# A change to a kernel

A Trainium2 kernel in raw Bass. Each change is traced through the code before it is run; then its result is given, and at the end why.

## The inputs

From the reference program:

~~~python
D_MODEL = 1024
BATCH = 1
SEQ = 256
DEPTH = 2
CHUNK = 64
EPS = 1e-6
N_A = DEPTH // 2
N_B = DEPTH - N_A
A_CHUNK = 128
A_DFF = 2 * D_MODEL
A_GROUPS = 8
A_GROUP_DIM = A_DFF // A_GROUPS
B_HEADS = 16
B_HEAD_DIM = D_MODEL // B_HEADS
N_LEFT_CHUNKS = 8
BAND = (N_LEFT_CHUNKS + 1) * CHUNK
MAX_REL = 256
ATTN_SCALE = B_HEAD_DIM ** -0.5
NEG_INF = -1e30
FFN_HIDDEN = -(-8 * D_MODEL // (3 * 256)) * 256
DEPTH_2 = 1
MEM_LEN = 256
HEAD_DIM = 64
NSA_HEADS = 8
NSA_KV_HEADS = 2
NSA_GROUP = NSA_HEADS // NSA_KV_HEADS
SB_HEADS = 8
MIX_WIDTH = (NSA_HEADS + SB_HEADS) * HEAD_DIM
CMP_LEN = 32
CMP_STRIDE = 16
CMP_HIDDEN = 256
SEL_BLOCK = 64
SEL_TOPK = 16
WINDOW = 512
Q_BLOCK = 128
ROT_DIM = HEAD_DIM // 4
ROPE_THETA = 500000.0
MEM_HEADS = 4
D_FF = 2816
NORM_EPS = 1e-6
NEG = -1e30
FORCE_SCORE = 1e4
KV_W = NSA_KV_HEADS * HEAD_DIM
IN_COLS = sum(IN_SPLITS)
_drawn_inputs = setup_inputs
def setup_inputs(seed=0):
    out = dict(first_inputs(seed))
    for name, value in second_inputs(seed + 1).items():
        if name != "x":
            out[name + "_2"] = value
    return out
def setup_inputs(seed=0):
    import zlib
    import numpy as np
    out = dict(_drawn_inputs(seed))
    spreads = {}
    factors = {'a_sgu_norm': 5.47,
     'kv_norm': 8.0,
     'b_norm': 8.0,
     'b_rel_bias': 5.303,
     'ffn_norm': 2.988,
     'nsa_q_norm_2': 8.0,
     'nsa_kc_norm_2': 8.0,
     'nsa_ks_norm_2': 8.0,
     'nsa_kw_norm_2': 8.0,
     'cmp_pos_k_2': 8.0,
     'cmp_pos_v_2': 3.128,
     'mem_x_norm_2': 8.0,
     'mem_kv_norm_2': 8.0,
     'mem_q_norm_2': 8.0,
     'mem_k_norm_2': 8.0,
     'ffn2_norm_2': 3.257}
    for name, (base, spread) in spreads.items():
        noise = np.random.default_rng([zlib.crc32(name.encode()), seed]).standard_normal(out[name].shape)
        drawn = base * np.exp(spread * noise) if base else spread * noise
        out[name] = __import__('jax').numpy.asarray(drawn.astype(out[name].dtype))
    for name, factor in factors.items():
        out[name] = (out[name] * factor).astype(out[name].dtype)
    return out
~~~

## The kernel

This version passes the check below. Parts that the changes do not touch are left out, as marked.

~~~python
from contextlib import ExitStack
import numpy as np
import concourse.bass as bass
from concourse import mybir
P = 128
F32 = mybir.dt.float32
F32R = mybir.dt.float32r
I32 = mybir.dt.int32
ALU = mybir.AluOpType
ACT = mybir.ActivationFunctionType
AX_X = mybir.AxisListType.X
TOK = 256
TT = TOK // P
D = 1024
KD = D // P
HEAD = 64
SCALE = HEAD ** -0.5
EPS = 1e-6
NEG = -1e30
A_DFF = 2048
A_GROUPS = 8
FFN = 2816
FFN_BLK = 256
FFN_NB = FFN // FFN_BLK
FFN_KT = FFN // P
B_HEADS = 16
IN_COLS = 2840
MIX_HEADS = 8
MEM_HEADS = 4
N_CMP = 15
CMP_HID = 256
ROT = 16
THETA = 500000.0
MEM_AT = 5
UNIT = 2048
RING = 4
RAW = 3
BLK = 512
(G_A, G_FFN0, G_KV, G_B, G_FFN1, G_MEMKV, G_FINAL, G_FFN2, G_MIX, G_MEMX, G_FFN3) = range(11)
GAINS = [("a_norm", 0), ("ffn_norm", 0), ("kv_norm", 0), ("b_norm", 0), ("ffn_norm", D), ("mem_kv_norm_2", 0),
         ("final_norm", 0), ("ffn1_norm_2", 0), ("mix_norm_2", 0), ("mem_x_norm_2", 0), ("ffn2_norm_2", 0)]
(R_A, R_FFN0, R_KV, R_FFN1, R_MEM, R_FINAL, R_FFN2, R_MIX, R_MEMX, R_FFN3) = range(10)
R_GATE = 15
SQUARES = ([(r, t) for r in range(5) for t in range(2)] + [(5, 0), (6, 0), (5, 1), (6, 1)]
           + [(r, t) for r in range(7, 10) for t in range(2)])
RSQRTS = SQUARES[:2] + [(R_GATE, 0)] + SQUARES[2:]
Z_Q, Z_KC, Z_VC, Z_KS, Z_VS, Z_KW, Z_VW, Z_G, Z_SQ, Z_SK, Z_SV = (
    0, 512, 640, 768, 896, 1024, 1152, 1280, 1304, 1816, 2328)
TWO_PI = 2.0 * np.pi
PI_A = 6.28125
PI_B = float(np.float32(np.round((TWO_PI - PI_A) * 2.0 ** 20) / 2.0 ** 20))
PI_C = float(TWO_PI - PI_A - PI_B)
ROUND = 1.5 * 2.0 ** 23
PI_MAX = 3.1415925
def build(nc, ins, out):
    units = []
    def part(w, r0, kt, c0, n):
        return w[r0:r0 + kt * P, c0:c0 + n].rearrange("(k p) n -> p k n", p=P)
    def by_columns(w, n_cols, start=0):
        first = len(units)
        for c0 in list(range(start, n_cols, BLK)) + list(range(0, start, BLK)):
            n = min(BLK, n_cols - c0)
            for k0 in range(0, KD, 4):
                units.append((4, n, [(0, part(w, k0 * P, 4, c0, n))]))
        return first
    def by_rows(w, rows):
        first = len(units)
        for k0 in range(0, rows // P, 2):
            units.append((2, D, [(0, part(w, k0 * P, 2, 0, D))]))
        return first
    def gate_up(wg, wu, u_off):
        first = len(units)
        for b in range(FFN_NB):
            for k0 in range(0, KD, 4):
                units.append((4, BLK, [(0, part(wg, k0 * P, 4, b * FFN_BLK, FFN_BLK)),
                                       (FFN_BLK, part(wu, k0 * P, 4, u_off + b * FFN_BLK, FFN_BLK))]))
        return first
    def narrow(w):
        units.append((8, 256, [(0, part(w, 0, 8, 0, 256))]))
        return len(units) - 1
    def ffn_units(wg, wu, u_off, wd):
        g = gate_up(wg, wu, u_off)
        return g, by_rows(wd, FFN)
    U_WIN = by_columns(ins["a_w_in"], 2 * A_DFF, A_DFF)
    U_WOUT = by_rows(ins["a_w_out"], A_DFF)
    U_FFN = [ffn_units(ins["ffn_w_gate_up"][0], ins["ffn_w_gate_up"][0], FFN, ins["ffn_w_down"][0])]
    U_KV = by_columns(ins["w_kv"], 2 * D)
    U_Q = by_columns(ins["b_w_q"], D)
    U_O = by_rows(ins["b_w_o"], D)
    U_FFN.append(ffn_units(ins["ffn_w_gate_up"][1], ins["ffn_w_gate_up"][1], FFN, ins["ffn_w_down"][1]))
    U_FFN.append(ffn_units(ins["ffn1_wg_2"], ins["ffn1_wu_2"], 0, ins["ffn1_wd_2"]))
    U_MIN = by_columns(ins["w_in_2"], IN_COLS)
    U_CMP = len(units)
# ... lines 94 to 96 left out
    U_MKV = narrow(ins["mem_wk_2"])
    narrow(ins["mem_wv_2"])
    U_MOUT = by_rows(ins["w_out_2"], D)
    U_MQ = narrow(ins["mem_wq_2"])
    U_MEMO = by_rows(ins["mem_wo_2"], MEM_HEADS * HEAD)
    U_FFN.append(ffn_units(ins["ffn2_wg_2"], ins["ffn2_wu_2"], 0, ins["ffn2_wd_2"]))
    N_UNITS = len(units)
    arrived = []
    count = [0] * RAW
    for u, (_, _, parts) in enumerate(units):
# ... lines 107 to 111 left out
    def blocks(k):
        c_at[0] += k
        return c_at[0] - k
    def banks(k):
        n_at[0] += k
        return n_at[0] - k
    def splits(k):
        m_at[0] += k
        return banks(k), m_at[0] - k
    def ffn_numbers(with_memory=False):
        tr = splits(4)
        c = blocks(FFN_NB)
        t, between = [], []
        for b in range(FFN_NB):
            if with_memory and b in (MEM_AT, MEM_AT + 1):
                n, m = splits(2)
                between.append((n - 2 * len(between), m - 2 * len(between)))
            t.append(splits(1))
        return dict(norm=tr, c=c, tr=t, cd=blocks(2), mem=between)
    def attention_order(n, ahead=1):
        order = [("S", i) for i in range(ahead)]
        for i in range(n):
            if i + ahead < n:
                order.append(("S", i + ahead))
            order.append(("P", i))
        return order
    def banks_list(n):
        return list(range(banks(n), n_at[0]))
    T_NORM_A = splits(4)
    C_WIN = blocks(8)
    MIX_ORDER = []
# ... lines 143 to 147 left out
    N_MIX = banks(16)
    M_MIX = m_at[0]
    m_at[0] += 8
    C_WOUT = blocks(2)
    F = [ffn_numbers()]
    T_KV = splits(4)
    T_Q = splits(4)
    C_KV = blocks(4)
    N_KT = banks(4)
    C_Q = blocks(2)
    N_QT = banks(4)
    N_ATT1 = banks_list(24)
    K_ATT1 = 0
    T_O = splits(4)
    C_O = blocks(2)
    F.append(ffn_numbers(True))
    T_MEM = F[1]["mem"]
    F.append(ffn_numbers())
    T_MIX2 = splits(4)
    C_MIN = blocks(6)
    N_CSEL = banks(1)
    N_CHID = banks(1)
    N_STQ = banks(4)
    N_HEADS = banks(3)
    N_CHT = banks(1)
    C_MKV = blocks(1)
    N_SB = banks_list(2)
    N_CKV = banks(2)
    N_SB += banks_list(2)
    N_CKT = banks(1)
    N_SB += banks_list(2)
    N_CS = banks(2)
    N_SB += banks_list(2)
    N_CP = banks(1)
    N_SB += banks_list(2)
    N_CO = banks(2)
    N_SB += banks_list(2)
    N_SW = banks_list(24)
    K_SW = 12
    T_MO = splits(4)
    C_MO = blocks(2)
    T_MX = splits(4)
    C_MQ = blocks(1)
    N_MQT = banks(2)
    N_MATT = banks_list(8)
    K_MATT = 24
    T_MEMO = splits(1)
    C_MEMO = blocks(2)
    F.append(ffn_numbers())
    with ExitStack() as ctx:
        def sb(name, shape, dt=F32, where=ctx):
            return where.enter_context(nc.sbuf_tensor(name, shape, dt))
        def sem(name):
            return ctx.enter_context(nc.semaphore(name))
        acc = [ctx.enter_context(nc.psum_tensor(f"acc{i}", [P, BLK], F32)) for i in range(4)]
        tb = [ctx.enter_context(nc.psum_tensor(f"turn{i}", [P, BLK], F32)) for i in range(4)]
# ... lines 204 to 206 left out
        xt = [sb("xt0", [P, 2, KD, TOK], F32R)]
# ... lines 208 to 215 left out
        X = sb("X", [P, TT, D])
# ... lines 217 to 221 left out
        earlier = sb("earlier", [P, TOK])
# ... lines 223 to 261 left out
            work = sb("work", [P, 3072], where=s)
# ... lines 263 to 276 left out
            hss = sb("hss", [P, 32], where=s)
            hrs = sb("hrs", [P, 32], where=s)
# ... lines 279 to 302 left out
        cmp_g = work[:, 2048:3072].rearrange("p (c l n) -> p c l n", c=2, l=16)
        sc2 = work[:, 0:1024].rearrange("p (b n) -> p b n", b=2)
# ... lines 305 to 313 left out
        s_lo = sem("weights_low")
        s_used = sem("weights_used")
# ... lines 316 to 321 left out
        s_tfree = sem("bank_read")
# ... lines 323 to 345 left out
        s_hn = sem("heads_ready")
        s_hsq = sem("head_squares")
        s_hrs = sem("head_rstd")
        s_cg = sem("cmp_inputs")
        s_chi = sem("cmp_high")
        s_clo = sem("cmp_low")
        s_chid = sem("cmp_hidden")
        s_ckn = sem("cmp_key_normed")
        s_cmx = sem("cmp_shifted")
        s_cexp = sem("cmp_exp")
        s_cp = sem("cmp_probs")
        s_sig = sem("sigmoids")
        s_a = sem("stick_weights")
        s_sbpv = sem("stick_pv")
        s_sbo = sem("stick_out")
        s_mq = sem("mem_q_ready")
        s_dch = sem("vector_chain")
        s_pch = sem("pool_chain")
        s_out = sem("stored")
        def xt_hl(buf):
            return lambda hl, k: xt[buf][:, hl, k, :]
        def uvt(hl, k):
            return xt[k // KD][:, hl, k % KD, :]
        def ht_hl(hl, k):
            return ht[:, hl, k, :]
        def norms_at(g):
            return g if g <= G_FINAL else g - 1
        def xt_rows(buf, hl, t, q):
            return xt[buf][:, hl, 4 * q:4 * q + 4, t * P:(t + 1) * P]
        def pair(src, hl, k):
            first = src(hl, k)
            return bass.AP(first.tensor, first.offset, [list(first.ap[0]), [1, BLK]])
        def rev(ap, n):
            return bass.AP(ap.tensor, ap.offset + n - 1, [list(x) for x in ap.ap[:-1]] + [[-1, n]])
        def spread(ap, dims):
            return bass.AP(ap.tensor, ap.offset, [list(ap.ap[0])] + dims)
        def items_of(tiles, causal_tiles=True, which=0):
            found = []
            for t in range(TT):
                nk = P * (t + 1) if causal_tiles else TOK
                nh = BLK // nk
                for half in range(2):
                    for j0 in range(0, tiles, nh):
                        found.append((t, half, nk, list(range(j0, j0 + nh)), which))
            return found
        ITEMS1 = items_of(8)
        ITEMS2 = items_of(4)
        ITEMS_SW = ITEMS2 + items_of(4, which=1)
# ... lines 394 to 396 left out
        def _(sp):
            for t in range(TT):
                sp.dma_start(X[:, t, :], ins["x"][0, t * P:(t + 1) * P, :]).then_inc(s_x[t], 16)
            for u, (kt, n, parts) in enumerate(units):
                if u >= RAW:
                    sp.wait_ge(s_lo, u - RAW + 1)
                slot = raw[:, u % RAW, 0:kt * n].rearrange("p (k n) -> p k n", k=kt)
                for c0, src in parts:
# ... lines 405 to 414 left out
        def _(pool):
            chain = [0]
            def link(i):
                chain[0] += 1
                i.then_inc(s_pch, 1)
                pool.wait_ge(s_pch, chain[0])
            def across(src, n):
                return bass.AP(src.tensor, src.offset, [[0, P], [1, n]])
            def load_gain(g):
                if g >= 2:
                    used = g - 2
                    if used == G_FINAL:
                        pool.wait_ge(s_xs, 2)
                    else:
                        pool.wait_ge(s_xn, 2 * norms_at(used) + 2)
                name, first = GAINS[g]
                src = bass.AP(ins[name].tensor, first, [[0, P], [1, D]])
                pool.dma_start(gain_rows[:, g % 2, :], src).then_inc(s_gain[g % 2], 16)
# ... lines 433 to 445 left out
            def rsqrt_of(dst, src, n, width, ready, value, done):
                pool.wait_ge(ready, value)
                link(nc.gpsimd.tensor_scalar(src, src, 1.0 / width, EPS, ALU.mult, ALU.add))
                nc.gpsimd.tensor_tensor(dst, src, halfpow[0:src.shape[0], 0:n], ALU.pow).then_inc(done, 1)
                finished[done] = finished.get(done, 0) + 1
                pool.wait_ge(done, finished[done])
            rows_at = [0]
            def row_rsqrts(n):
                for _ in range(n):
                    r, t = RSQRTS[rows_at[0]]
                    rows_at[0] += 1
                    if r == R_GATE:
                        rsqrt_of(rstd[:, r, :], ss[:, r, :], TT, A_DFF, s_vstat, 1, s_rstd)
                    else:
                        rsqrt_of(rstd[:, r, t:t + 1], ss[:, r, t:t + 1], 1, D, s_stat, SQUARES.index((r, t)) + 1, s_rstd)
            row_rsqrts(2)
            for dst, src in loads:
                pool.dma_start(dst, src).then_inc(s_const, 16)
            load_gain(G_FFN0)
            pool.wait_ge(s_const, 48)
            nc.gpsimd.memset(w_sp[HEAD:P, :, 0:HEAD], 0.0).then_inc(s_built, 1)
            pool.wait_ge(s_built, 3)
            link(nc.gpsimd.memset(causal[:], 0.0))
            link(nc.gpsimd.affine_select(out=causal[:], in_=causal[:], compare_op=ALU.is_ge, fill=NEG, base=P,
# ... lines 470 to 484 left out
            nc.gpsimd.affine_select(out=heads_of[:], in_=heads_of[:], compare_op=ALU.is_ge, fill=0.0, base=15,
                                    pattern=[[16, 8]], channel_multiplier=-1).then_inc(s_built, 1)
            pool.wait_ge(s_built, 4)
            row_rsqrts(3)
            load_gain(G_KV)
            row_rsqrts(2)
            load_gain(G_B)
            pool.wait_ge(s_read, F[0]["cd"] + 2)
            table = ins["b_rel_bias"]
            pool.dma_start(rel[:], bass.AP(table.tensor, 2 * TOK + 1 - 384, [[1, P], [2 * TOK + 1, B_HEADS], [1, TOK]])
                           ).then_inc(s_stage, 16)
            pool.wait_ge(s_stage, 16)
            nc.gpsimd.memset(rel[0:HEAD, :, 0:HEAD], NEG).then_inc(s_rel, 1)
            pool.wait_ge(s_rel, 1)
            load_gain(G_FFN1)
            row_rsqrts(2)
            load_gain(G_MEMKV)
            pool.wait_ge(s_tfree, F[1]["norm"][0] + 4)
            pool.dma_start(xn[:], ins["mem_2"][0].rearrange("(t p) d -> p t d", p=P)).then_inc(s_meml, 16)
            for i, name in enumerate(("mem_q_norm_2", "mem_k_norm_2")):
                pool.dma_start(mgain[:, i], across(ins[name], HEAD)).then_inc(s_meml, 16)
            row_rsqrts(2)
            load_gain(G_FINAL)
# ... lines 508 to 511 left out
            load_gain(G_MEMX)
            pool.wait_ge(s_read, F[2]["cd"] + 2)
            for i, v in enumerate(THETA ** (-np.arange(0, ROT, 2, dtype=np.float32) / np.float32(ROT))):
                link(nc.gpsimd.memset(freq[:, i:i + 1], float(np.float32(v))))
            link(nc.gpsimd.memset(posi[:], 0))
            for i, name in enumerate(("nsa_q_norm_2", "nsa_ks_norm_2", "nsa_kw_norm_2", "nsa_kc_norm_2")):
                pool.dma_start(gain12[:, i, :], across(ins[name], HEAD)).then_inc(s_mixl, 16)
            for i, x in enumerate("kv"):
                pool.dma_start(pe_t[:, i, :], ins[f"cmp_pos_{x}_t"]).then_inc(s_mixl, 16)
                pool.dma_start(w2[:, i], ins[f"cmp_w2_{x}_2"].rearrange("(m p) d -> p m d", p=P)).then_inc(s_mixl, 16)
            pool.dma_start(posi[:, 0:TT], ins["positions_t"]).then_inc(s_mixl, 16)
            for g in range(2):
                pool.dma_start(posi[16 * g:16 * g + N_CMP, 2:3], ins["positions_ends_t"]).then_inc(s_mixl, 16)
            rsqrt_of(hrs[:, 0:24], hss[:, 0:24], 24, HEAD, s_hsq, 1, s_hrs)
            rsqrt_of(hrs[0:32, 24:25], hss[0:32, 24:25], 1, HEAD, s_hsq, 2, s_hrs)
            row_rsqrts(2)
            load_gain(G_FFN3)
            rsqrt_of(mrs[:], mss[:], 16, HEAD, s_hsq, 3, s_hrs)
            row_rsqrts(2)
        @block.scalar
        def _(act):
            done = [0]
            def split_to(n):
                for u in range(done[0], min(n, N_UNITS)):
                    kt, w, _ = units[u]
                    act.wait_ge(s_loaded[u % RAW], arrived[u])
                    if u >= RING:
                        act.wait_ge(s_used, u - RING + 1)
                    nc.scalar.activation(w_hi[:, u % RING, 0:kt * w], raw[:, u % RAW, 0:kt * w],
                                         ACT.Copy).then_inc(s_hi, 1)
                done[0] = max(done[0], n)
            def squares(r, t, src, ready, value, plain=None):
                act.wait_ge(ready, value)
                at = SQUARES.index((r, t))
                if at:
                    act.wait_ge(s_stat, at)
                nc.scalar.activation(xn[:, t, :] if plain is None else plain, src[:, t, :], ACT.Square,
                                     accum_out=ss[:, r, t:t + 1]).then_inc(s_stat, 1)
            def high(n, dst):
                act.wait_ge(s_turned, n + 1)
                src = tb[n % 4][:]
                if len(dst.shape) == 3:
                    src = src.rearrange("p (k n) -> p k n", k=dst.shape[1])
                nc.scalar.activation(dst, src, ACT.Copy).then_inc(s_thi, 1)
            def high_rows(tr, buf, t):
                for q in range(2):
                    high(tr[0] + 2 * t + q, xt_rows(buf, 0, t, q))
            def norm_stage(r, w, c, tr, u_next, between=(2, 3, 4)):
                squares(r, 0, X, s_row, w + 1)
                split_to(u_next + between[0])
                high_rows(tr, 0, 0)
                split_to(u_next + between[1])
                squares(r, 1, X, s_read, c + 2)
                split_to(u_next + between[2])
                high_rows(tr, 0, 1)
            def ffn(f):
                u0, c0, tr = U_FFN[f][0], F[f]["c"], F[f]["tr"]
                for b in range(FFN_NB):
                    act.wait_ge(s_used, u0 + 2 * b + 2)
                    if b >= 2:
                        act.wait_ge(s_read, c0 + b - 1)
# ... lines 573 to 586 left out
            def softmax(items, k0, scores, negmax, sums, weights_at={}):
                for i, (t, half, nk, js, which) in enumerate(items):
                    if i in weights_at:
                        split_to(weights_at[i])
                    act.wait_ge(s_max, k0 + i + 1)
                    for e, j in enumerate(js):
                        seg = scores[:, i % scores.shape[1], e * nk:(e + 1) * nk]
                        last = nc.scalar.activation(seg, seg, ACT.Exp, bias=negmax[:, i, e:e + 1],
                                                    accum_out=sums(t, j, half, which))
                    last.then_inc(s_exp, 1)
# ... lines 597 to 604 left out
            for b in range(8):
                act.wait_ge(s_used, U_WIN + 2 * b + 2)
                for t in range(TT):
                    last = nc.scalar.activation(uv[:, t, (b + 4) % 8 * BLK:((b + 4) % 8 + 1) * BLK],
# ... lines 609 to 620 left out
            for b in range(6):
# ... lines 622 to 624 left out
                else:
                    u_done = U_Q + 2 * (b - 4) + 2
                act.wait_ge(s_used, u_done)
                if b >= 4:
                    act.wait_ge(s_turned, N_KT + 2 * (b - 4) + 2)
# ... lines 630 to 656 left out
            for b in range(6):
                n = min(BLK, IN_COLS - b * BLK)
                act.wait_ge(s_used, U_MIN + 2 * b + 2)
                for t in range(TT):
                    last = nc.scalar.activation(z[:, t, b * BLK:b * BLK + n], acc[2 * ((C_MIN + b) % 2) + t][:, 0:n],
                                                ACT.Copy)
                last.then_inc(s_read, 1)
                split_to(U_MIN + 2 * b + 6)
                if b == 1:
                    act.wait_ge(s_ang, 1)
                    for i in range(2):
                        nc.scalar.activation(trig[:, i, :, 0, :], angr[:, i], ACT.Sin).then_inc(s_trig, 1)
                if b == 4:
                    act.wait_ge(s_cg, 4)
                    nc.scalar.activation(cmp_hl[0][:], cmp_g, ACT.Copy).then_inc(s_chi, 1)
            act.wait_ge(s_read, C_MIN + 6)
            nc.scalar.activation(gate[:], z[:, :, Z_G:Z_G + 24], ACT.Sigmoid).then_inc(s_gate, 1)
            act.wait_ge(s_turned, N_CHID + 1)
            nc.scalar.activation(hidg[:], tb[N_CHID % 4][0:32, :].rearrange("p (i m) -> p i m", i=2),
                                 ACT.Gelu_apprx_tanh).then_inc(s_chid, 1)
            split_to(U_MKV + 2)
            order = attention_order(6)
            for i in range(6):
                if i == 2:
                    act.wait_ge(s_used, U_MKV + 2)
                    for t in range(TT):
                        src = acc[2 * (C_MKV % 2) + t]
                        nc.scalar.activation(mqk[:, t, 4:8, :], src[:, 0:256].rearrange("p (h d) -> p h d", d=HEAD),
                                             ACT.Copy)
                        last = nc.scalar.activation(mval[:, t, :], src[:, 256:512], ACT.Copy)
                    last.then_inc(s_read, 1)
                    split_to(U_MOUT + 2)
                if i == 4:
                    split_to(U_MOUT + 4)
                    act.wait_ge(s_cmx, 1)
                    nc.scalar.activation(cmp_s, cmp_s, ACT.Exp, scale=SCALE).then_inc(s_cexp, 1)
# ... lines 693 to 696 left out
                else:
                    act.wait_ge(s_tfree, N_HEADS + 3)
                nc.scalar.activation(sc2[:, i % 2], tb[n % 4][:], ACT.Sigmoid, scale=SCALE).then_inc(s_sig, 1)
                nc.scalar.activation(sn2[:, i % 2], tb[n % 4][:], ACT.Sigmoid, scale=-SCALE).then_inc(s_sig, 1)
            softmax(ITEMS_SW, K_SW, sc_sw, nm2, lambda t, j, g, w: sum2[:, w, t, 4 * g + j:4 * g + j + 1])
            for t in range(TT):
                high_rows(T_MO, 0, t)
            split_to(U_MOUT + 4)
            norm_stage(R_MEMX, 5, C_MO, T_MX, U_MQ, (1, 1, 1))
            act.wait_ge(s_used, U_MQ + 1)
            for t in range(TT):
                last = nc.scalar.activation(mqk[:, t, 0:4, :], acc[2 * (C_MQ % 2) + t][:, 0:256].rearrange(
# ... lines 709 to 716 left out
        def _(dve):
            done = [0]
            chain = [0]
            V = nc.vector
            def link(i):
                chain[0] += 1
                i.then_inc(s_dch, 1)
                dve.wait_ge(s_dch, chain[0])
            def split_to(n):
                for u in range(done[0], min(n, N_UNITS)):
                    kt, w, _ = units[u]
                    dve.wait_ge(s_hi, u + 1)
                    V.tensor_tensor(w_lo[:, u % RING, 0:kt * w], raw[:, u % RAW, 0:kt * w],
                                    w_hi[:, u % RING, 0:kt * w].bitcast(F32), ALU.subtract).then_inc(s_lo, 1)
                done[0] = max(done[0], n)
            def low(n, m, dst, hi):
                dve.wait_ge(s_thi, m + 1)
                src = tb[n % 4][:]
                if len(dst.shape) == 3:
                    src = src.rearrange("p (k n) -> p k n", k=dst.shape[1])
                V.tensor_tensor(dst, src, hi.bitcast(F32), ALU.subtract).then_inc(s_tfree, 1)
            def low_pair(n, m, src, k):
                low(n, m, pair(src, 1, k), pair(src, 0, k))
            def low_rows(tr, buf, t):
                for q in range(2):
                    i = 2 * t + q
                    low(tr[0] + i, tr[1] + i, xt_rows(buf, 1, t, q), xt_rows(buf, 0, t, q))
            def scaled(src, r, g, t, dst=None, done=None):
                dve.wait_ge(s_rstd, RSQRTS.index((r, t)) + 1)
                dve.wait_ge(s_gain[g % 2], 16 * (g // 2 + 1))
                dst = xn if dst is None else dst
                V.scalar_tensor_tensor(dst[:, t, :], src[:, t, :], rstd[:, r, t:t + 1], gain_rows[:, g % 2, :],
                                       ALU.mult, ALU.mult).then_inc(s_xn if done is None else done, 1)
# ... lines 750 to 765 left out
            def norm_stage(w, c, u_last, factor, r, g, tr, between=(2, 3, 4)):
                u_next = u_last + 1
                residual(w, c, u_last, 0, factor)
                scaled(X, r, g, 0)
                split_to(u_next + between[0])
                low_rows(tr, 0, 0)
                residual(w, c, u_last, 1, factor)
                split_to(u_next + between[1])
                scaled(X, r, g, 1)
                split_to(u_next + between[2])
                low_rows(tr, 0, 1)
# ... lines 777 to 795 left out
            def copy_bank(n, dst, cols=BLK):
                dve.wait_ge(s_turned, n + 1)
                V.tensor_copy(dst, tb[n % 4][:, 0:cols]).then_inc(s_tfree, 1)
# ... lines 799 to 876 left out
            def rel_bias(item):
                t, half, nk, js, _ = item
                first = rel[:, 2 * js[0] + half, 0:nk]
                return bass.AP(first.tensor, first.offset + nk - 1, [list(first.ap[0]), [2 * TOK, len(js)], [-1, nk]])
# ... lines 881 to 924 left out
            parts = ((0, 8, Z_Q), (8, 2, Z_KS), (10, 2, Z_KW))
            def z_heads(t, c0, nh):
                return z[:, t, c0:c0 + nh * HEAD].rearrange("p (h d) -> p h d", d=HEAD)
            for t in range(TT):
# ... lines 929 to 935 left out
                else:
                    r.then_inc(s_hsq, 1)
            split_to(U_MIN + 10)
            link(V.memset(cmp_g, 0.0))
            copy_bank(N_CSEL, cmp_a.rearrange("p c g i -> p (c g i)"))
            dve.wait_ge(s_tfree, N_CSEL + 1)
            for i in range(2):
                for g in range(2):
                    V.tensor_tensor(cmp_g[:, i, :, 16 * g:16 * g + N_CMP],
                                    spread(cmp_a[:, i, g, :], [[1, 16], [8, N_CMP]]),
                                    spread(pe_t[:, i, :], [[1, 16], [0, N_CMP]]), ALU.add).then_inc(s_cg, 1)
            split_to(U_MIN + 12)
            dve.wait_ge(s_chi, 1)
            V.tensor_tensor(cmp_hl[1][:], cmp_g, cmp_hl[0][:].bitcast(F32), ALU.subtract).then_inc(s_clo, 1)
            dve.wait_ge(s_hrs, 1)
            dve.wait_ge(s_trig, 2)
            link(V.tensor_copy(trig[:, :, :, 1, :], trig[:, :, :, 0, :]))
            for t in range(TT):
                for i, (h0, nh, c0) in enumerate(parts):
                    heads = nr[:, t, h0:h0 + nh, :]
                    if i == 0:
                        split_to(U_MIN + 13 + t)
                        link(V.tensor_tensor(heads.rearrange("p (j g) d -> p g j d", g=2),
                                             z_heads(t, c0, nh).rearrange("p (g j) d -> p g j d", g=2),
                                             spread(hrs[:, 12 * t:12 * t + 8], [[4, 2], [1, 4], [0, HEAD]]), ALU.mult))
                    else:
                        link(V.tensor_tensor(heads, z_heads(t, c0, nh),
                                             spread(hrs[:, 12 * t + h0:12 * t + h0 + nh], [[1, nh], [0, HEAD]]),
                                             ALU.mult))
                    link(V.tensor_tensor(heads, heads, spread(gain12[:, i, :], [[0, nh], [1, HEAD]]), ALU.mult))
            def rope(x, t, nh, a, b, rows=P):
                x16 = x[:, :, 0:ROT]
                for y, i in ((a, 1), (b, 0)):
                    cs = spread(trig[0:rows, i, t, :, :], [[0, nh], [1, ROT]])
                    link(V.tensor_tensor(y, x16, cs, ALU.mult))
                link(V.tensor_tensor(x[:, :, 0:8], a[:, :, 0:8], b[:, :, 8:16], ALU.subtract))
                return V.tensor_tensor(x[:, :, 8:16], a[:, :, 8:16], b[:, :, 0:8], ALU.add)
            split_to(U_CMP + 4)
            dve.wait_ge(s_chid, 1)
            V.memset(tiny[:], 0.0).then_inc(s_tfree, 1)
            for i in range(4):
                copy_bank(N_STQ + i, (sqt, skt)[i // 2][:, 2 * (i % 2):2 * (i % 2) + 2, :].rearrange("p k n -> p (k n)"))
            rot_a = xn[:, 0, 0:192].rearrange("p (h d) -> p h d", d=ROT)
# ... lines 979 to 1001 left out
            def o_heads(t, c0):
                return z[:, t, Z_SQ + c0:Z_SQ + c0 + BLK].rearrange("p (h d) -> p h d", d=HEAD)
            def per_head(ap):
                return spread(ap, [[1, 8], [0, HEAD]])
            def heads3(ap):
                return ap.rearrange("p (h d) -> p h d", d=HEAD)
            shares = cmp_s.rearrange("p (t g j n) -> p t g j n", t=2, g=2, j=4)
            rows = cmp_s.rearrange("p (r n) -> p r n", n=16)
            def compressed_heads():
                n = N_CKV
                dve.wait_ge(s_turned, n + 1)
                V.tensor_copy(kcn[:, 2, :], tb[n % 4][0:32, 0:HEAD]).then_inc(s_tfree, 1)
                dve.wait_ge(s_tfree, n + 1)
                link(V.tensor_tensor(kcn[:, 0, :], kcn[:, 2, :], kcn[:, 2, :], ALU.mult))
                V.tensor_reduce(hss[0:32, 24:25], kcn[:, 0, :], AX_X, ALU.add).then_inc(s_hsq, 1)
                dve.wait_ge(s_turned, n + 2)
                V.tensor_tensor(vbd[:], spread(tb[(n + 1) % 4][:], [[0, 8], [1, HEAD]]),
                                spread(heads_of[:], [[1, 8], [0, HEAD]]), ALU.mult).then_inc(s_tfree, 1)
            def compressed_keys():
                dve.wait_ge(s_hrs, 2)
                link(V.tensor_scalar(kcn[:, 0, :], kcn[:, 2, :], hrs[0:32, 24:25], None, ALU.mult))
                link(V.tensor_tensor(kcn[:, 0, :], kcn[:, 0, :], gain12[0:32, 3, :], ALU.mult))
                link(rope(kcn[:, 0:1, :], 2, 1, rot_a[0:32, 0:1, :], rot_b[0:32, 0:1, :], 32))
                V.tensor_copy(kcn[:, 1, :], kcn[:, 0, :]).then_inc(s_ckn, 1)
                copy_bank(N_CKT, kct[:], 32)
            def compressed_scores():
                for g in range(2):
                    n = N_CS + g
                    dve.wait_ge(s_turned, n + 1)
                    V.tensor_tensor(shares[:, :, g],
                                    tb[n % 4][:, 0:P].rearrange("p (t j n) -> p t j n", t=2, j=4),
                                    spread(cmp_add[:], [[16, 2], [0, 4], [1, 16]]), ALU.add).then_inc(s_tfree, 1)
                dve.wait_ge(s_tfree, N_CS + 2)
                link(V.tensor_reduce(cmx[:], rows, AX_X, ALU.max))
                V.tensor_tensor(rows, rows, spread(cmx[:], [[1, 16], [0, 16]]), ALU.subtract).then_inc(s_cmx, 1)
            def compressed_shares():
                dve.wait_ge(s_cexp, 1)
                for g in range(2):
                    p4 = shares[:, :, g]
                    V.tensor_tensor(p4, p4, spread(cmp_keep[:], [[16, 2], [0, 4], [1, 16]]), ALU.mult).then_inc(s_cp, 1)
                dve.wait_ge(s_cp, 2)
                link(V.tensor_reduce(csum[:, 0, :], rows, AX_X, ALU.add))
# ... lines 1044 to 1049 left out
            def compressed_out():
                for t in range(TT):
                    n = N_CO + t
                    dve.wait_ge(s_turned, n + 1)
                    V.tensor_tensor(o_heads(t, 0), heads3(tb[n % 4][:]), per_head(wgt[:, 0, t, :]), ALU.mult
                                    ).then_inc(s_tfree, 1)
# ... lines 1056 to 1058 left out
            for pos, (what, i) in enumerate(order):
# ... lines 1060 to 1065 left out
                n = N_SB[pos]
                t, half, nk, js, _ = ITEMS2[i]
                nh = len(js)
                c0 = P * (1 - t)
                if what == "S":
                    dve.wait_ge(s_sig, 2 * i + 2)
                    for e in range(nh):
                        seg = slice(e * nk, (e + 1) * nk)
                        r = V.tensor_tensor_scan(rev(scan2[:, i % 2, seg], nk), rev(sn2[:, i % 2, seg], nk),
                                                 rev(later[:, c0:c0 + nk], nk), 1.0, ALU.mult, ALU.max)
                        if e == 0:
                            r.then_inc(s_tfree, 1)
                    a3 = sc2[:, i % 2, :].rearrange("p (h k) -> p h k", h=nh)
                    s3 = scan2[:, i % 2, :].rearrange("p (h k) -> p h k", h=nh)
                    link(V.tensor_tensor(a3, a3, spread(earlier[:, c0:c0 + nk], [[0, nh], [1, nk]]), ALU.mult))
                    V.tensor_tensor(a3[:, :, 0:nk - 1], a3[:, :, 0:nk - 1], s3[:, :, 1:nk], ALU.mult).then_inc(s_a, 1)
                else:
                    if i >= 2:
                        dve.wait_ge(s_sbpv, i - 1)
                    copy_bank(n, pt2[:, i % 2, :])
            dve.wait_ge(s_sbpv, 6)
            for t in range(TT):
                V.tensor_copy(o_heads(t, BLK), heads3(acc[t][:])).then_inc(s_sbo, 1)
            def causal_bias(item):
                t, half, nk, js, _ = item
                return spread(causal[:, P * (1 - t):P * (1 - t) + nk], [[0, len(js)], [1, nk]])
            def combine(i):
                link(V.reciprocal(rs2[:, i], sum2[:, i]))
                link(V.tensor_tensor(wgt[:, i + 1], spread(gate[:, 0, i + 1:i + 2], [[24, 2], [3, 8]]), rs2[:, i],
                                     ALU.mult))
                dve.wait_ge(s_pv, K_SW + 6 * (i + 1))
                for t in range(TT):
                    part_o = xn[:, t, i * BLK:(i + 1) * BLK]
                    link(V.tensor_tensor(heads3(part_o), heads3(acc[(2, 0)[i] + t][:]), per_head(wgt[:, i + 1, t, :]),
                                         ALU.mult))
                    V.tensor_tensor(o_heads(t, 0), o_heads(t, 0), heads3(part_o), ALU.add).then_inc(s_o, 1)
                dve.wait_ge(s_o, 4 + 2 * (i + 1))
# ... lines 1103 to 1110 left out
            link(V.tensor_tensor(msq[:].rearrange("p t h d -> p (t h) d"), all_heads, all_heads, ALU.mult))
            V.tensor_reduce(mss[:], msq[:].rearrange("p t h d -> p (t h) d"), AX_X, ALU.add).then_inc(s_hsq, 1)
            dve.wait_ge(s_hrs, 3)
            link(V.tensor_tensor(all_heads, all_heads, spread(mrs[:], [[1, 16], [0, HEAD]]), ALU.mult))
            for t in range(TT):
# ... lines 1116 to 1125 left out
            for t in range(TT):
                V.tensor_tensor(xn[:, t, 0:256].rearrange("p (h d) -> p h d", d=HEAD),
                                acc[t][:, 0:256].rearrange("p (h d) -> p h d", d=HEAD),
                                spread(rs3[:, t, :], [[1, 4], [0, HEAD]]), ALU.mult).then_inc(s_o, 1)
            low_pair(T_MEMO[0], T_MEMO[1], xt_hl(0), 0)
            norm_stage(6, C_MEMO, U_MEMO, None, R_FFN3, G_FFN3, F[3]["norm"])
# ... lines 1132 to 1135 left out
        def _(pe):
            mm = nc.tensor.matmul
            def take(n):
                if n >= 4:
                    pe.wait_ge(s_tfree, n - 3)
                return tb[n % 4]
            def turn(n, sources, before=None):
                b = take(n)
                for i, src in enumerate(sources):
                    last = nc.tensor.transpose(b[:, i * P:(i + 1) * P], src, ident[:])
                    if i == 0 and before:
                        last.then_inc(before, 1)
                last.then_inc(s_turned, 1)
            def turn_out(tr, src):
                for i in range(4):
                    turn(tr[0] + i, [src(i // 2, k) for k in range(4 * (i % 2), 4 * (i % 2) + 4)])
            def product(o, lhs, rhs, start, stop):
                mm(o, lhs[0], rhs[0], start=start, stop=False)
                mm(o, lhs[0], rhs[1], start=False, stop=False)
                return mm(o, lhs[1], rhs[0], start=False, stop=stop)
            def weights(u, k, n, c0=0, w=None):
                w = n if w is None else w
                return [x[:, u % RING, k * n + c0:k * n + c0 + w] for x in (w_hi, w_lo)]
            def by_columns_unit(u, c, src, k0, last_k):
                kt, n, _ = units[u]
                if k0 == 0 and c >= 2:
                    pe.wait_ge(s_read, c - 1)
                pe.wait_ge(s_lo, u + 1)
                for k in range(kt):
                    for t in range(TT):
                        tok = slice(t * P, (t + 1) * P)
                        last = product(acc[2 * (c % 2) + t][:, 0:n], [src(hl, k0 + k)[:, tok] for hl in range(2)],
                                       weights(u, k, n), k0 + k == 0, k0 + k == last_k)
                last.then_inc(s_used, 1)
            def by_columns_block(u, c, src):
                for i in range(2):
                    by_columns_unit(u + i, c, src, 4 * i, KD - 1)
# ... lines 1173 to 1229 left out
            def turn_rows(tr, g, t, ready=None):
                pe.wait_ge(s_xn, 2 * norms_at(g) + t + 1)
                for q in range(2):
                    turn(tr[0] + 2 * t + q, [xn[:, t, k * P:(k + 1) * P] for k in range(4 * q, 4 * q + 4)])
# ... lines 1234 to 1236 left out
                def turn_hidden(b):
                    pe.wait_ge(s_read, c0 + b + 1)
                    turn(tr[b][0], [hh[:, b % 2, t, k * P:(k + 1) * P] for k in range(2) for t in range(TT)])
# ... lines 1240 to 1250 left out
                def values():
                    i, pos = waiting.pop(0)
                    t, half, nk, js, w = items[i]
                    pe.wait_ge(s_tfree, ns[pos] + 1)
                    if i in vready:
                        pe.wait_ge(*vready[i])
                    last = None
                    for e, j in enumerate(js):
                        for kk in range(nk // P):
                            last = mm(o(t, j, half, w), pts[0][:, i % 2, e * nk + kk * P:e * nk + (kk + 1) * P],
                                      v(kk, j, half, w), start=kk == 0, stop=kk == nk // P - 1)
                    last.then_inc(pts[1], 1)
# ... lines 1263 to 1314 left out
            def turn_qk(n, b, c):
                pe.wait_ge(s_read, c + 1)
                for i in range(2):
                    turn(n + i, [qk[:, b, t, (2 * i + k) * P:(2 * i + k + 1) * P] for k in range(2) for t in range(TT)])
# ... lines 1319 to 1346 left out
            for b in range(2, 6):
                by_columns_block(U_MIN + 2 * b, C_MIN + b, xt_hl(0))
                if b == 2:
# ... lines 1350 to 1359 left out
                    last.then_inc(s_turned, 1)
            pe.wait_ge(s_clo, 1)
            b = take(N_CHID)
            for i in range(2):
                for l in range(16):
                    u = U_CMP + 2 * i + l // 8
                    if l % 8 == 0:
                        pe.wait_ge(s_lo, u + 1)
                    last = product(b[0:32, i * CMP_HID:(i + 1) * CMP_HID], [x[:, i, l, :] for x in cmp_hl],
                                   weights(u, l % 8, CMP_HID), l == 0, l == 15)
                    if l % 8 == 7 and (i, l) != (1, 15):
                        last.then_inc(s_used, 1)
            last.then_inc(s_turned, 1)
            pe.wait_ge(s_read, C_MIN + 6)
            for i in range(4):
                c0 = (Z_SQ, Z_SK)[i // 2] + 2 * (i % 2) * P
                turn(N_STQ + i, [z[:, t, c0 + k * P:c0 + (k + 1) * P] for k in range(2) for t in range(TT)],
                     s_used if i == 0 else None)
            pe.wait_ge(s_hn, 1)
            for i in range(3):
                turn(N_HEADS + i, [nr[:, t, h:h + 2, :] for h in (4 * i, 4 * i + 2) for t in range(TT)])
            pe.wait_ge(s_chid, 1)
            b = take(N_CHT)
            for i in range(2):
                for m in range(2):
                    last = nc.tensor.transpose(b[:, (2 * i + m) * 32:(2 * i + m + 1) * 32],
                                               hidg[:, i, m * P:(m + 1) * P], ident[0:32, 0:32])
            last.then_inc(s_turned, 1)
            def compressed_heads():
                for i in range(2):
                    u = U_MKV + i
                    pe.wait_ge(s_lo, u + 1)
                    for k in range(KD):
                        for t in range(TT):
                            last = product(acc[2 * (C_MKV % 2) + t][:, i * 256:(i + 1) * 256],
                                           [xt[1][:, hl, k, t * P:(t + 1) * P] for hl in range(2)],
                                           weights(u, k, 256), k == 0, k == KD - 1)
                    last.then_inc(s_used, 1)
                pe.wait_ge(s_tfree, N_CHT + 1)
                b = take(N_CKV)
                for m in range(2):
                    last = mm(b[0:32, 0:HEAD], hid[:, m, :], w2[:, 0, m, :], start=m == 0, stop=m == 1)
                last.then_inc(s_turned, 1)
                b = take(N_CKV + 1)
                for m in range(2):
                    last = mm(b[:, 0:HEAD], hidrep[:, m, :], w2[:, 1, m, :], start=m == 0, stop=m == 1)
                last.then_inc(s_turned, 1)
            def compressed_keys():
                pe.wait_ge(s_ckn, 1)
                b = take(N_CKT)
                nc.tensor.transpose(b[:, 0:32], kcn[:, 0:2, :], ident[0:32, 0:32]).then_inc(s_turned, 1)
            def compressed_scores():
                pe.wait_ge(s_tfree, N_CKT + 1)
                for g in range(2):
                    b = take(N_CS + g)
                    rows = slice(64 * g, 64 * g + 64)
                    for t in range(TT):
                        for j in range(4):
                            c0 = 64 * t + 16 * j
                            last = mm(b[:, c0:c0 + 16], z[rows, t, j * P:(j + 1) * P], kct[rows, 16 * g:16 * g + 16],
                                      start=True, stop=True)
                    last.then_inc(s_turned, 1)
            def compressed_shares():
                pe.wait_ge(s_cp, 2)
                b = take(N_CP)
                for t in range(TT):
                    last = nc.tensor.transpose(b[:, t * P:(t + 1) * P], cmp_s[:, t * P:(t + 1) * P],
                                               ident[:])
                last.then_inc(s_turned, 1)
            def compressed_out():
                pe.wait_ge(s_tfree, N_CP + 1)
                for t in range(TT):
                    b = take(N_CO + t)
                    last = mm(b[:], cmp_st[:, t * P:(t + 1) * P], vbd[:].rearrange("p h d -> p (h d)"), start=True, stop=True)
                    last.then_inc(s_turned, 1)
# ... lines 1435 to 1451 left out
            for t in range(TT):
# ... lines 1453 to 1455 left out
                else:
                    pe.wait_ge(s_lo, U_MQ + 1)
                pe.wait_ge(s_tfree, T_MX[0] + 2 * t + 2)
                for k in range(KD):
                    last = product(acc[2 * (C_MQ % 2) + t][:, 0:256],
                                   [xt[0][:, hl, k, t * P:(t + 1) * P] for hl in range(2)],
                                   weights(U_MQ, k, 256), k == 0, k == KD - 1)
            last.then_inc(s_used, 1)
            pe.wait_ge(s_mq, 4)
            for i in range(2):
# ... lines 1466 to 1479 left out
_WEIGHTS = ["a_w_in", "a_w_out", "w_kv", "b_w_q", "b_w_o", "ffn_w_gate_up", "ffn_w_down", "ffn1_wg_2", "ffn1_wu_2",
            "ffn1_wd_2", "w_in_2", "cmp_w1_k_2", "cmp_w1_v_2", "cmp_w2_k_2", "cmp_w2_v_2", "w_out_2", "mem_wq_2",
            "mem_wk_2", "mem_wv_2", "mem_wo_2", "ffn2_wg_2", "ffn2_wu_2", "ffn2_wd_2"]
_PLAIN = ["x", "mem_2", "a_norm", "ffn_norm", "kv_norm", "b_norm", "ffn1_norm_2", "mix_norm_2", "mem_x_norm_2",
          "mem_kv_norm_2", "ffn2_norm_2", "a_sgu_norm", "b_rel_bias", "final_norm", "nsa_q_norm_2", "nsa_ks_norm_2",
          "nsa_kw_norm_2", "nsa_kc_norm_2", "mem_q_norm_2", "mem_k_norm_2"]
def kernel(**inputs):
# ... lines 1487 to 1497 left out
    for name, a in arrays.items():
        sent[f"in_{name}"] = a
        aps[name] = nc.dram_tensor(f"in_{name}", a.shape, mybir.dt.from_np(a.dtype), kind="ExternalInput").ap()
        if name in _WEIGHTS and len(a.shape) == 3 and a.shape[0] == 1:
            aps[name] = aps[name][0]
    out = nc.dram_tensor("out", (1, TOK, D), F32, kind="ExternalOutput").ap()
# ... lines 1504 to 1507 left out
~~~

## The check

Each version is built for the chip and then run in the instruction-level simulator with its race detector on. The run must end, and the outputs must be finite and agree with the reference within bounds. A version can fail by a data race, a semaphore race, a deadlock, NaN or inf, wrong values, a read of memory that it has not written, or a refusal by the build. The simulator fills memory that was never written with NaN and refuses most reads of bytes that still belong to an earlier tile.

## Change 1, to the kernel above

~~~diff
--- before.py
+++ after.py
@@ -355,6 +355,7 @@
         s_cexp = sem("cmp_exp")
         s_cp = sem("cmp_probs")
         s_sig = sem("sigmoids")
+        s_seen = sem("stick_masked")
         s_a = sem("stick_weights")
         s_sbpv = sem("stick_pv")
         s_sbo = sem("stick_out")
@@ -523,7 +524,15 @@
             for g in range(2):
                 pool.dma_start(posi[16 * g:16 * g + N_CMP, 2:3], ins["positions_ends_t"]).then_inc(s_mixl, 16)
             rsqrt_of(hrs[:, 0:24], hss[:, 0:24], 24, HEAD, s_hsq, 1, s_hrs)
-            rsqrt_of(hrs[0:32, 24:25], hss[0:32, 24:25], 1, HEAD, s_hsq, 2, s_hrs)
+            for i in range(6):
+                if i == 2:
+                    rsqrt_of(hrs[0:32, 24:25], hss[0:32, 24:25], 1, HEAD, s_hsq, 2, s_hrs)
+                t, half, nk, js, _ = ITEMS2[i]
+                a3 = sc2[:, i % 2, :].rearrange("p (h k) -> p h k", h=len(js))
+                pool.wait_ge(s_sig, 2 * i + 1)
+                nc.gpsimd.tensor_tensor(a3, a3, spread(earlier[:, P * (1 - t):P * (1 - t) + nk], [[0, len(js)], [1, nk]]),
+                                        ALU.mult).then_inc(s_seen, 1)
+                pool.wait_ge(s_seen, i + 1)
             row_rsqrts(2)
             load_gain(G_FFN3)
             rsqrt_of(mrs[:], mss[:], 16, HEAD, s_hsq, 3, s_hrs)
@@ -666,7 +675,7 @@
                     act.wait_ge(s_ang, 1)
                     for i in range(2):
                         nc.scalar.activation(trig[:, i, :, 0, :], angr[:, i], ACT.Sin).then_inc(s_trig, 1)
-                if b == 4:
+                if b == 3:
                     act.wait_ge(s_cg, 4)
                     nc.scalar.activation(cmp_hl[0][:], cmp_g, ACT.Copy).then_inc(s_chi, 1)
             act.wait_ge(s_read, C_MIN + 6)
@@ -677,7 +686,7 @@
             split_to(U_MKV + 2)
             order = attention_order(6)
             for i in range(6):
-                if i == 2:
+                if i == 3:
                     act.wait_ge(s_used, U_MKV + 2)
                     for t in range(TT):
                         src = acc[2 * (C_MKV % 2) + t]
@@ -945,8 +954,6 @@
                                     spread(cmp_a[:, i, g, :], [[1, 16], [8, N_CMP]]),
                                     spread(pe_t[:, i, :], [[1, 16], [0, N_CMP]]), ALU.add).then_inc(s_cg, 1)
             split_to(U_MIN + 12)
-            dve.wait_ge(s_chi, 1)
-            V.tensor_tensor(cmp_hl[1][:], cmp_g, cmp_hl[0][:].bitcast(F32), ALU.subtract).then_inc(s_clo, 1)
             dve.wait_ge(s_hrs, 1)
             dve.wait_ge(s_trig, 2)
             link(V.tensor_copy(trig[:, :, :, 1, :], trig[:, :, :, 0, :]))
@@ -954,7 +961,6 @@
                 for i, (h0, nh, c0) in enumerate(parts):
                     heads = nr[:, t, h0:h0 + nh, :]
                     if i == 0:
-                        split_to(U_MIN + 13 + t)
                         link(V.tensor_tensor(heads.rearrange("p (j g) d -> p g j d", g=2),
                                              z_heads(t, c0, nh).rearrange("p (g j) d -> p g j d", g=2),
                                              spread(hrs[:, 12 * t:12 * t + 8], [[4, 2], [1, 4], [0, HEAD]]), ALU.mult))
@@ -963,6 +969,10 @@
                                              spread(hrs[:, 12 * t + h0:12 * t + h0 + nh], [[1, nh], [0, HEAD]]),
                                              ALU.mult))
                     link(V.tensor_tensor(heads, heads, spread(gain12[:, i, :], [[0, nh], [1, HEAD]]), ALU.mult))
+                if t == 0:
+                    dve.wait_ge(s_chi, 1)
+                    V.tensor_tensor(cmp_hl[1][:], cmp_g, cmp_hl[0][:].bitcast(F32), ALU.subtract).then_inc(s_clo, 1)
+                split_to(U_MIN + 13 + t)
             def rope(x, t, nh, a, b, rows=P):
                 x16 = x[:, :, 0:ROT]
                 for y, i in ((a, 1), (b, 0)):
@@ -1077,7 +1087,7 @@
                             r.then_inc(s_tfree, 1)
                     a3 = sc2[:, i % 2, :].rearrange("p (h k) -> p h k", h=nh)
                     s3 = scan2[:, i % 2, :].rearrange("p (h k) -> p h k", h=nh)
-                    link(V.tensor_tensor(a3, a3, spread(earlier[:, c0:c0 + nk], [[0, nh], [1, nk]]), ALU.mult))
+                    dve.wait_ge(s_seen, i + 1)
                     V.tensor_tensor(a3[:, :, 0:nk - 1], a3[:, :, 0:nk - 1], s3[:, :, 1:nk], ALU.mult).then_inc(s_a, 1)
                 else:
                     if i >= 2:
@@ -1385,16 +1395,16 @@
                     last = nc.tensor.transpose(b[:, (2 * i + m) * 32:(2 * i + m + 1) * 32],
                                                hidg[:, i, m * P:(m + 1) * P], ident[0:32, 0:32])
             last.then_inc(s_turned, 1)
+            def memory_product(i):
+                u = U_MKV + i
+                pe.wait_ge(s_lo, u + 1)
+                for k in range(KD):
+                    for t in range(TT):
+                        last = product(acc[2 * (C_MKV % 2) + t][:, i * 256:(i + 1) * 256],
+                                       [xt[1][:, hl, k, t * P:(t + 1) * P] for hl in range(2)],
+                                       weights(u, k, 256), k == 0, k == KD - 1)
+                last.then_inc(s_used, 1)
             def compressed_heads():
-                for i in range(2):
-                    u = U_MKV + i
-                    pe.wait_ge(s_lo, u + 1)
-                    for k in range(KD):
-                        for t in range(TT):
-                            last = product(acc[2 * (C_MKV % 2) + t][:, i * 256:(i + 1) * 256],
-                                           [xt[1][:, hl, k, t * P:(t + 1) * P] for hl in range(2)],
-                                           weights(u, k, 256), k == 0, k == KD - 1)
-                    last.then_inc(s_used, 1)
                 pe.wait_ge(s_tfree, N_CHT + 1)
                 b = take(N_CKV)
                 for m in range(2):
@@ -1404,7 +1414,9 @@
                 for m in range(2):
                     last = mm(b[:, 0:HEAD], hidrep[:, m, :], w2[:, 1, m, :], start=m == 0, stop=m == 1)
                 last.then_inc(s_turned, 1)
+                memory_product(0)
             def compressed_keys():
+                memory_product(1)
                 pe.wait_ge(s_ckn, 1)
                 b = take(N_CKT)
                 nc.tensor.transpose(b[:, 0:32], kcn[:, 0:2, :], ident[0:32, 0:32]).then_inc(s_turned, 1)
~~~

### Trace

1. The hunks, in order.
 - New semaphore `s_seen`.
 - Pool: a six-trip loop multiplies `sc2[:, i % 2]` by `earlier` in place. The `hrs[0:32, 24:25]` rsqrt moves inside it, at `i == 2`.
 - ACT: the `cmp_hl[0]` copy moves from block 4 to block 3.
 - ACT: the read of the C_MKV banks moves from `i == 2` to `i == 3`.
 - DVE: the `cmp_hl[1]` subtraction moves behind the t = 0 heads, and `split_to(U_MIN + 13 + t)` moves to the end of each t.
 - DVE: the linked multiply of `a3` by `earlier` becomes `dve.wait_ge(s_seen, i + 1)`.
 - PE: the two memory products become `memory_product(0)` after the N_CKV matmuls and `memory_product(1)` before the N_CKT transpose.

2. `s_seen`: only Pool increments it, once per item, and Pool itself waits for `i + 1` each trip. The values are 1 to 6 and DVE waits for the same ones, so no other increment can meet them.

3. Pool operands: `sc2` is a view of `work` in SBUF, and `earlier` is `sb("earlier", [P, TOK])`, also SBUF. There is no PSUM operand.
 - Item 0 has t = 0, nk = 128 and four heads, with offset 128. Items for t = 1 have nk = 256, two heads and offset 0. The views match what DVE used.
 - Does `s_sig >= 2*i + 1` cover the right write? ACT raises it first for `sc2`, then for `sn2`. At i = 0 the value 1 means `sc2` slot 0 is complete; at i = 3 it is 7, and at i = 5 it is 11. ACT is strict FIFO, so this holds.

4. Can Pool and DVE wait on each other?
 - Pool does items 0 and 1, then waits for `s_hsq` 2, which DVE gives in `compressed_heads`.
 - The bank numbers put that after the first two stick banks, so DVE needs `s_seen` 1 and 2 at most before it. Pool gave both earlier.
 - `compressed_keys` waits for `s_hrs` 2, which Pool gives before it waits for `s_sig` 5.
 - The S step of item 2 needs `s_seen` 3, after that. No cycle appears.

5. ACT block 3: `act.wait_ge(s_cg, 4)` follows `split_to(U_MIN + 12)`.
 - DVE reaches the `s_cg` increments after `split_to(U_MIN + 10)`, whose high halves ACT made at b = 2.
 - PE block 4 needs `s_lo` U_MIN + 10 and `s_read` C_MIN + 3, both available while ACT waits.
 - DVE's following `split_to(U_MIN + 12)` uses high halves already issued. That closes it.

6. The later `cmp_hl[1]` on DVE: it needs `s_chi` 1 from ACT block 3, which does not depend on unit U_MIN + 12.
 - ACT at b = 5 issues up to U_MIN + 16. The load of unit U_MIN + 15 needs `s_lo` U_MIN + 13, which DVE gives after t = 0.
 - DVE's route there needs `s_hrs` 1 and `s_trig` 2, both from earlier work.
 - PE waits for `s_clo` only after block 5. No loop closes on itself.
 - `nr` and `cmp_hl` have left-out allocations, so an overlap with `cmp_g` cannot be judged from them.

7. Memory products.
 - C_MKV counts to block 63 if the left-out counters start at 0: 8 + 2 + 13 + 4 + 2 + 2 + 13 + 13 + 6 precede it. It therefore uses `acc[2]` and `acc[3]`.
 - The stick output is read from `acc[t]`, that is `acc[0]` and `acc[1]`, so the PV matmuls between the two halves use other banks.
 - Does the second half's first matmul damage the first half? The Trainium skill on PSUM says the flag clears written-bits over the bank, not data. Columns 0:256 have finished accumulating by then, so their sums remain.
 - `s_used` still rises for U_MKV and then U_MKV + 1.

8. ACT at `i == 3`: it waits for `s_used` U_MKV + 2. PE's order by bank number is S0, S1, CKV, P0, S2, CKT, P1, S3.
 - `memory_product(1)` comes before the N_CKT transpose, after S2, which ACT serves at i = 2. It needs nothing from item 3.
 - ACT's `split_to(U_MOUT + 2)` then comes one item later. DVE's matching split stands in lines left out.

9. The DVE S step, run by hand for i = 0 (nh = 4, nk = 128).
 - Four `V.tensor_tensor_scan(rev(scan2[:, i % 2, seg], nk), ...)` write columns 0:128, 128:256, 256:384 and 384:512 of slot 0. Only the first carries `r.then_inc(s_tfree, 1)`; scans 1 to 3 carry no increment.
 - The old next line was `link(V.tensor_tensor(a3, a3, spread(earlier...)))`. Its `link` waited on `s_dch` for an instruction issued after all four scans, and so held the queue until the scans had also drained.
 - The new line is `dve.wait_ge(s_seen, i + 1)`.
 - The last instruction reads `s3[:, :, 1:nk]`, where `s3` is the view of `scan2[:, i % 2, :]`.

10. Does anything else order the scans before that read?
 - `s_seen` 1 comes from Pool, which waited only for `s_sig` 1 and its own earlier work. `s_sig` comes from ACT's sigmoid. Neither depends on a scan, so `s_seen` may already be 1 while the scans run.
 - The `s_tfree` increment of the first scan is not waited for here, and it would not cover the later three.
 - No other DVE compute instruction stands between the last scan and the multiply. A wait is handled by the sequencer alone and is not an intervening op.

11. Does DVE's own order suffice? The Trainium skill's VectorE page says it does not: the drain between two DVE ops does not make a same-engine read-after-write safe. It measured a stale tail of a tile just written, and removed it by a semaphore or an intervening DVE op.
 - Here the multiply reads `scan2` columns 385:512, written by the scan directly before it, with neither.
 - For i = 3 (t = 1, nh = 2, nk = 256), the second scan writes 256:512 and the multiply reads 257:512. For i = 5 the same holds in slot 1. All six items have the fault.
 - The removed multiply thus carried two duties: masking, which Pool now does, and the wait for the scans, which nothing now does.

12. The remaining `sc2` hazards: PE reads `a3` after `s_a`, which follows DVE's `s_seen` wait, so Pool's last column is covered too. ACT's reuse of the slot is guarded in lines partly left out.

13. Weighing: no deadlock, illegal operand or semaphore ambiguity was found in the printed lines. The one fault is the unordered write and read of `scan2` on the Vector engine, present from the first stick item on every schedule, because no semaphore path joins the scans to the reader. The forecast is that the race detector reports a data race on `scan2`, before any comparison of values.

Verdict before the run: it fails with a data race (chance of passing: 6 in 100).

### Result

The version failed with a data race.

~~~text
RaceCondition: Single-core race (core 0)
READ(work) without proper synchronization with prior op WRITE(work) which is DVE instruction #504, but this READ is only synchronized with DVE instructions through #496.
Prior Instruction I-2995 : DVE TensorScalarPtr wait:S[sigmoids]>=2 out=[dt.float32@work_set+2175:[[3072, 128], [-1, 128]]] in=[dt.float32@work_set+1151:[[3072, 128], [-1, 128]], 1, dt.float32@later_set+255:[[256, 128], [-1, 128]]] op0=AluOpType.mult reverse0=False op1=AluOpType.max reverse1=False apply_transpose=False is_tensor_scalar_addr=False is_scalar_tensor_tensor=True is_tensor_tensor_scan=True negate_second_output=False  update:S[bank_read]++1
Current Instruction I-3000 : DVE TensorTensor wait:S[stick_masked]>=1 out=[dt.float32@work_set:[[3072, 128], [128, 4], [1, 127]]] in=[dt.float32@work_set:[[3072, 128], [128, 4], [1, 127]], dt.float32@work_set+2049:[[3072, 128], [128, 4], [1, 127]]] op=AluOpType.mult  update:S[stick_weights]++1
~~~

## Trying a fix

Steps 9 to 11 found this fault. I-2995, the prior WRITE (DVE #504), is item 0's first scan, ending at work+2175; I-3000 reads from work+2049, synchronized only through #496. A repair must make DVE wait for the last scan before that multiply; Pool's `s_seen` cannot cover it.

~~~diff
--- before.py
+++ after.py
@@ -1088,4 +1088,5 @@
                     a3 = sc2[:, i % 2, :].rearrange("p (h k) -> p h k", h=nh)
                     s3 = scan2[:, i % 2, :].rearrange("p (h k) -> p h k", h=nh)
+                    link(r)
                     dve.wait_ge(s_seen, i + 1)
                     V.tensor_tensor(a3[:, :, 0:nk - 1], a3[:, :, 0:nk - 1], s3[:, :, 1:nk], ALU.mult).then_inc(s_a, 1)
~~~

After the loop `r` is the last scan, which carries no other increment because every item has two or four heads. `link(r)` raises `s_dch` and waits for it, so all scans, completing in order, precede the read. The six links replace the six removed, and Pool keeps the masking. The new wait needs only DVE's own work. The remaining risk is a fault hidden so far in the later items, the moved splits or left-out slot guards. Chance of passing: 84 in 100.

The patched version passed the check.

The pass confirms that waiting for each item's last scan removes the race, and that the simulator accepts the Pool loop and the moved splits and products together. It does not prove any of those hunks alone, and the patched version was not run on a chip. The patch cures the fault. It gives up only the multiply's freedom to start before the scans finish. `link(r)` could equally stand after the `s_seen` wait. In the try, work+2175 is the highest column of the first scan: its reversed access starts there and runs down to work+2048.

## Why change 1 failed

The deciding rule is from the Trainium skill's VectorE page: the drain between DVE ops does not make a same-engine read-after-write safe. Before the change, the `s_dch` wait of the linked masking multiply, queued behind the scans, held the reader.

Harm on a chip is unclear. The page measured stale data in a just-written tail, and one intervening op removed it. Here the last scan's segment is read after 381 earlier elements per partition at nk = 128.

The trace in hindsight. The forecast of the trace was right, and steps 9 to 11 decided it. The message names the first scan, whereas step 11 stressed the last; step 10 covered all of them by noting that nothing orders any scan before the read.

Recounted: C_MKV is 63, hence `acc[2]` and `acc[3]`, given counters starting at 0; item 0 has four heads of 128.

Steps 6, 7, 8 and 12 rested partly on left-out lines: the allocations, the counters, DVE's later split and the `sc2` reuse. The patched version passed with the Pool loop and the moved products kept, so the simulator supports those reorderings taken together.

To carry over. When an op that carries a linked wait is removed or moved to another engine, check whether its wait also ordered earlier writes on its old engine before the next reader. A semaphore from the new engine covers only that engine's own work up to the increment and what it waited for.
